# A change to a kernel

A Trainium2 kernel in raw Bass. Each change is traced through the code before it is run; then its result is given, and at the end why.

## The inputs

From the reference program:

~~~python
D_MODEL = 1024
BATCH = 1
SEQ = 512
DEPTH = 2
HEAD_DIM = 64
N_HEADS = D_MODEL // HEAD_DIM
SB_HEADS = N_HEADS // 2
NSA_HEADS = N_HEADS - SB_HEADS
NSA_KV_GROUPS = 2
FOX_HEADS = N_HEADS
CMP_LEN = 32
CMP_STRIDE = 16
SEL_LEN = 64
SEL_TOP = 16
WINDOW = 512
N_BRANCH = 3
Q_BLOCK = 128
ROPE_THETA = 500000.0
ROT_DIM = HEAD_DIM // 4
D_FF = 256 * ((8 * D_MODEL // 3 + 255) // 256)
CONV_WIDTH = 3
NORM_EPS = 1e-6
N_EVEN = (DEPTH + 1) // 2
N_ODD = DEPTH // 2
SB_W = SB_HEADS * HEAD_DIM
NSA_QW = NSA_HEADS * HEAD_DIM
NSA_KVW = NSA_KV_GROUPS * HEAD_DIM
EVEN_SPLITS = (SB_W, SB_W, SB_W, NSA_QW) + (NSA_KVW,) * 6 + (NSA_HEADS * N_BRANCH,)
EVEN_IN = sum(EVEN_SPLITS)
FOX_W = FOX_HEADS * HEAD_DIM
ODD_SPLITS = (FOX_W, FOX_W, FOX_W, FOX_HEADS)
ODD_IN = sum(ODD_SPLITS)
N_ATT_HEADS = 8
ATT_W = N_ATT_HEADS * HEAD_DIM
N_IDX_HEADS = 4
IDX_DIM = HEAD_DIM
INDEX_TOPK_MAX = 256
D_SSM = D_MODEL
SSM_HEAD_DIM = 64
N_SSM_HEADS = D_SSM // SSM_HEAD_DIM
N_GROUPS = 2
def setup_inputs(seed=0):
    out = dict(first_inputs(seed))
    for name, value in second_inputs(seed + 1).items():
        if name != "x":
            out[name + "_2"] = value
    return out
def setup_inputs(seed=0):
    import zlib
    import numpy as np
    out = dict(_drawn_inputs(seed))
    spreads = {}
    factors = {'attn_norm': 3.016,
     'ev_cmp_pos_k': 8.0,
     'ffn_conv_b': 3.983,
     'final_norm': 2.742,
     'b_ada_2': 2.801,
     'norm_g_2': 3.016,
     'conv_b_2': 8.0,
     'd_skip_2': 3.855,
     'ssm_norm_g_2': 4.88}
    for name, (base, spread) in spreads.items():
        noise = np.random.default_rng([zlib.crc32(name.encode()), seed]).standard_normal(out[name].shape)
        drawn = base * np.exp(spread * noise) if base else spread * noise
        out[name] = jnp.asarray(drawn.astype(out[name].dtype))
    for name, factor in factors.items():
        out[name] = (out[name] * factor).astype(out[name].dtype)
    return out
~~~

## The kernel

This version passes the check below. Parts that the changes do not touch are left out, as marked.

~~~python
from collections import namedtuple
from contextlib import ExitStack
import numpy as np
import concourse.bass as bass
from concourse import mybir
F32 = mybir.dt.float32
F32R = mybir.dt.float32r
BF16 = mybir.dt.bfloat16
ALU = mybir.AluOpType
ACT = mybir.ActivationFunctionType
AX = mybir.AxisListType
P = 128
D = 1024
KD = D // P
SEQ = 512
NT = SEQ // P
DH = 64
# ... lines 18 to 199 left out
        for _ in steps:
            pass
def spread(*counts):
    return [i for _, i in sorted(((step + 0.5) / n, i) for i, n in enumerate(counts) for step in range(n))]
# ... lines 204 to 242 left out
    def mark(self, key=None, n=1):
        self.count += n
        assert key is None or key not in self.at, key
        self.at[key] = self.count
        return self.sem, n
# ... lines 248 to 254 left out
    def take(self, pe, key, pool=ALL_BANKS):
        n = self.turn.get(pool, 0)
        self.turn[pool] = n + 1
        place = pool[n % len(pool)]
        if place in self.last:
            name, count = self.known["drained"][self.last[place]] if self.known else (next(iter(self.signals)), 1)
            pe.wait_ge(self.signals[name].sem, count)
        self.last[place] = key
        self.at[key] = place
        return self.places[place]
    def __getitem__(self, key):
        return self.places[self.known["at"][key] if self.known else 0]
    def drain(self, key, name):
        self.drained[key] = (name, self.signals[name].count)
SIGNALS = ["bank_filled", "act_made", "dve_made", "pool_made"]
def build(nc, ins, out, known=None, final=False):
# ... lines 271 to 278 left out
    with ExitStack() as ctx:
# ... lines 280 to 293 left out
        arena = sb("arena", [P, ARENA])
# ... lines 295 to 298 left out
        signals = {name: Signal(ctx.enter_context(nc.semaphore(name)), known and known["signals"][name], final)
                   for name in SIGNALS}
        filled, act_made, dve_made, pool_made = (signals[n] for n in SIGNALS)
        places = dict(enumerate(psum))
        places[NBANK] = last_bank
        banks = Banks(places, signals, known)
# ... lines 305 to 320 left out
        def cstb(name):
            o, w = CB[name]
            return cb[:, o:o + w]
# ... lines 324 to 326 left out
        class Area:
            def __init__(self, base=0):
                self.at = base
            def take(self, *shape):
                n = int(np.prod(shape))
                a = arena[:, self.at:min(self.at + n, ARENA)]
                self.at += n
                assert self.at <= ARENA, self.at
                if len(shape) == 2:
                    a = a.rearrange("p (a b) -> p a b", a=shape[0])
                elif len(shape) == 3:
                    a = a.rearrange("p (a b c) -> p a b c", a=shape[0], b=shape[1])
                return a
# ... lines 340 to 346 left out
            def take16(self, n):
                a = arena[:, self.at:self.at + n // 2].bitcast(BF16)
                self.at += n // 2
                return a
# ... lines 351 to 353 left out
        def mm(pe, *args, done=None, ends=None, **kw):
            i = pe.matmul(*args, **kw)
            if done is not None:
                i.then_inc(*filled.mark(done))
                if ends is not None:
                    filled.at["panel", ends] = filled.count
            elif ends is not None:
                i.then_inc(*filled.mark(("panel", ends)))
            return i
# ... lines 363 to 369 left out
        def tile_of(pe):
# ... lines 371 to 374 left out
            if kinds[panel] == "split":
                if j == 0:
                    pe.wait_ge(*(pool_made if panel in lo_on_pool else dve_made)["w_lo", panel])
# ... lines 378 to 407 left out
        def keep_up(eng, who, key, ahead=PARTS - 1):
# ... lines 409 to 412 left out
            while split_at[who] <= min(upto, len(splits) - 1):
# ... lines 414 to 425 left out
                elif (who == "pool") == (p in lo_on_pool):
                    eng.wait_ge(*act_made["w_hi", p])
                    eng.tensor_tensor(wparts[:, slot, 1, :, :], ring[:, p % RAW, :, :],
                                      wparts[:, slot, 0, :, :].bitcast(F32), ALU.subtract)\
                       .then_inc(*(pool_made if who == "pool" else dve_made).mark(("w_lo", p)))
# ... lines 431 to 454 left out
        def act_square(act, key, src, k, ring, waits, scale=1.0, depth=4):
            for w in waits:
                act.wait_ge(*w)
            if k >= depth:
                act.wait_ge(*pool_made[key, "sum", max(1, k - depth)])
            act.activation(ring[:, k % depth, :], src[:, k, :], ACT.Square, scale=scale)\
               .then_inc(*act_made.mark((key, "sq", k)))
        def pool_sum(pool, key, dst, ring, k, depth=4):
# ... lines 463 to 465 left out
            if k > 1:
                pool.wait_ge(*pool_made[key, "sum", k - 1])
            pool.tensor_tensor(dst, ring[:, 0, :] if k == 1 else dst, ring[:, k % depth, :], ALU.add)\
                .then_inc(*pool_made.mark((key, "sum", k)))
        def pe_by_token(pe, key, sums, weight, last):
            pe.wait_ge(*pool_made["means"])
            pe.wait_ge(*pool_made[last])
# ... lines 473 to 476 left out
        def dve_inverse(dve, key, r):
            dve.wait_ge(*filled[key, "ms"])
            dve.tensor_scalar(r, banks[key, "ms"][:, 0:NT], EPS, None, ALU.add).then_inc(*dve_made.mark((key, "eps")))
# ... lines 480 to 555 left out
        def softmax_maps(key, maps, Pb, PT, mx, sm, ready, two=ALL_BANKS, out=ALL_BANKS, dve_every=2):
# ... lines 557 to 619 left out
            def dve_part(dve):
                for i in range(M + 3):
# ... lines 622 to 645 left out
                    if i >= 3:
# ... lines 647 to 651 left out
                        if m["add"] is not None:
                            dve.wait_ge(*m["add"])
                            dve.scalar_tensor_tensor(out=m["out"], in0=o, scalar=sm(j), in1=m["out"], op0=ALU.mult,
                                                     op1=ALU.add).then_inc(*dve_made.mark((key, "out", j)))
# ... lines 656 to 707 left out
        def project(items, ready, rtmp, vt, table=None, vt_free=None, pool=ALL_BANKS, norm=None, first=False, summed=False):
# ... lines 709 to 749 left out
            def drained(eng, i):
# ... lines 751 to 765 left out
                if norm is None:
                    eng.activation(dst, src, ACT.Copy, scale=it.get("scale", 1.0)).then_inc(*made.mark(mark))
                else:
                    r = rstd[0:src.shape[0], norm.slot, :]
                    eng.scalar_tensor_tensor(out=dst, in0=src, scalar=it.get("scale", 1.0), in1=r, op0=ALU.mult,
                                             op1=ALU.mult).then_inc(*made.mark(mark))
# ... lines 772 to 878 left out
        def act_conv_start(act, key, n, cv, src, w, b):
            act.activation(cv, src, ACT.Identity, bias=b, scale=w).then_inc(*act_made.mark((key, "tap", n)))
# ... lines 881 to 889 left out
        def rope_parts(key, n, dst, table, width=SEQ, pool=ALL_BANKS, made=act_made):
# ... lines 891 to 896 left out
            def dve_part(dve, tmp):
# ... lines 898 to 903 left out
                dve.tensor_tensor(dst, dst, tmp, ALU.add).then_inc(*dve_made.mark((key, "roped", n)))
# ... lines 905 to 926 left out
        def pool_means(pool):
            pool.memset(mean_of[:, 0:1], 1.0 / D).then_inc(*pool_made.mark("mean_d"))
            pool.memset(mean_of[:, 1:2], 2.0 / D).then_inc(*pool_made.mark("means"))
# ... lines 930 to 952 left out
        def dve_x(dve):
# ... lines 954 to 958 left out
            dve.tensor_scalar(r, mean0, EPS, None, ALU.add).then_inc(*dve_made.mark(("h0", "eps")))
# ... lines 960 to 986 left out
        B = Area(A.at)
# ... lines 988 to 990 left out
        B = Area(A.at)
# ... lines 992 to 1093 left out
        def act_cmp(act):
            for qt in range(NT):
                act.wait_ge(*dve_made["csub", qt, 1])
                act.activation(cpx, cpx, ACT.Exp).then_inc(*act_made.mark(("cexp", qt)))
# ... lines 1098 to 1109 left out
        def dve_cmp(dve):
            for qt in range(NT):
# ... lines 1112 to 1130 left out
                dve.tensor_reduce(den, by_head(cpx), AX.X, ALU.add).then_inc(*dve_made.mark(("cden", qt)))
# ... lines 1132 to 1134 left out
                dve.tensor_tensor(den, den, dzero, ALU.add).then_inc(*dve_made.mark(("cd1", qt)))
# ... lines 1136 to 1194 left out
        for b in range(2):
            for qt in range(NT):
                for h in range(8):
# ... lines 1198 to 1200 left out
                    maps.append(dict(
# ... lines 1202 to 1208 left out
                        add=dve_made["cout", qt] if b == 0 else dve_made["nsa", "out", qt * 8 + h]))
# ... lines 1210 to 1216 left out
        def pe_sb(pe):
# ... lines 1218 to 1228 left out
            def sums(h, kt):
# ... lines 1230 to 1234 left out
                if not last:
# ... lines 1236 to 1238 left out
                    if not both:
                        pe.wait_ge(*pool_made["later", h, kt])
# ... lines 1241 to 1261 left out
        def act_sb(act):
            def head(h, kt):
# ... lines 1264 to 1268 left out
                act.activation(za[kt], za[kt], ACT.Exp, scale=-1.0).then_inc(*act_made.mark(("z2", h, kt)))
            def weights(h, kt):
# ... lines 1271 to 1273 left out
                act.activation(aa[kt], from_kt(banks["z", h, kt], kt), ACT.Exp).then_inc(*act_made.mark(("a", h, kt)))
# ... lines 1275 to 1313 left out
        def pool_sb(pool):
            for step in range(SB * STEPS + 4):
                h, r = divmod(step, STEPS)
                if h < SB and r == 4:
# ... lines 1318 to 1321 left out
                    pool.tensor_tensor(later1, sp[2][:, P:2 * P], sp[3], ALU.add).then_inc(*pool_made.mark(("later", h, 1)))
                    pool.wait_ge(*dve_made["sp", h, 1])
                    pool.tensor_tensor(later0[:, 0:P], sp[1][:, P:2 * P], sp[2][:, 0:P], ALU.add)\
                        .then_inc(*pool_made.mark(("later0", h)))
                    pool.wait_ge(*pool_made["later", h, 1])
                    pool.tensor_tensor(later0[:, P:2 * P], sp[1][:, 2 * P:3 * P], later1, ALU.add)\
                        .then_inc(*pool_made.mark(("later", h, 0)))
# ... lines 1329 to 1348 left out
        def ffn(layer, norm, nxt, arena_free):
            key = f"f{layer}"
            scale = rstd[:, norm.slot, :]
# ... lines 1352 to 1498 left out
        def act_f(act):
# ... lines 1500 to 1502 left out
            act.activation(lf[0:16, :], lf[0:16, :], ACT.Exp, scale=-1.0).then_inc(*act_made.mark("f2"))
# ... lines 1504 to 1596 left out
        def dve_xn(dve):
# ... lines 1598 to 1603 left out
            dve.tensor_scalar(r2, r2, EPS, None, ALU.add).then_inc(*dve_made.mark("ms2+"))
# ... lines 1605 to 1613 left out
        def pool_y(pool, k):
# ... lines 1615 to 1617 left out
            pool.tensor_tensor(xT[:, k, :], xT[:, k, :], rstd[:, 0, :], ALU.mult).then_inc(*pool_made.mark(("xn", "r", k)))
            pool.wait_ge(*pool_made["xn", "r", k])
            pool.tensor_scalar(xT[:, k, :], xT[:, k, :], col("final_norm", 0, k), None, ALU.mult)\
                .then_inc(*pool_made.mark(("xn", "y", k)))
        then(pe=pe_xn, act=act_xn, dve=dve_xn)
        ROPE32 = ("perm32", rot[:, 0, :], rot[:, 1, :])
        def block2(l, nxt, hfree, arena_free):
# ... lines 1625 to 1635 left out
            xbc = A.take(12, SEQ)
# ... lines 1637 to 1639 left out
            mask = A.take16(3 * SEQ)
# ... lines 1641 to 1649 left out
            PT = A.take(3, SEQ)
# ... lines 1651 to 1653 left out
            def act_vdw(act):
                act.wait_ge(*filled[K + "vdw", 0])
                bank = banks[K + "vdw", 0]
                act.activation(vt_wi[0:4, :], bank[96:100, :], ACT.Copy, scale=0.5).then_inc(*act_made.mark((K + "wi", "T", 0)))
                act.activation(vt_v[0:DH, :], bank[0:DH, :], ACT.Copy).then_inc(*act_made.mark((K + "v", "T", 0)))
            def dve_vdw(dve):
                dve.wait_ge(*filled[K + "vdw", 0])
                dve.wait_ge(*act_made[K + "v", "T", 0])
                dve.tensor_scalar(dts[0:16, 0, :], banks[K + "vdw", 0][DH:DH + 16, :], dtb, None, ALU.add)\
# ... lines 1663 to 1678 left out
            later = [item(K + "q", n, "rope", q[:, n, :], scale=SCALE) for n in range(4)]
# ... lines 1680 to 1684 left out
            def conv(chunks, silu_now, pool=ALL_BANKS):
                def pe_conv(pe):
                    for n in chunks:
                        linear = pe_linear_steps(pe, K + "xbc", n, hT, KD, None, pool)
                        for _ in range(3):
                            next(linear, None)
                            yield
                def silu(act, n):
                    act.wait_ge(*dve_made[K + "xbc", "taps", n, 2])
                    act.activation(xbc[:, n, :], xbc[:, n, :], ACT.Silu).then_inc(*act_made.mark((K + "xbc", "silu", n)))
                def act_conv(act):
                    for i, n in enumerate(chunks):
                        keep_up(act, "act", (K + "xbc", n))
# ... lines 1698 to 1701 left out
                        act_bank(act, (K + "xbc", n))
                        act_conv_start(act, K + "xbc", n, xbc[:, n, :], banks[K + "xbc", n][:, :], xw(3, n),
# ... lines 1704 to 1707 left out
                def dve_conv(dve):
                    for n in chunks:
                        keep_up(dve, "dve", (K + "xbc", n))
                        yield
                        yield
                        dve_conv_taps(dve, K + "xbc", n, xbc[:, n, :], banks[K + "xbc", n][:, :],
                                      [xw(2, n), xw(1, n), xw(0, n)])
                        banks.drain((K + "xbc", n), "dve_made")
                        yield
                def pool_conv(pool):
                    for n in chunks:
                        keep_up(pool, "pool", (K + "xbc", n))
# ... lines 1720 to 1723 left out
            def late_silu(act):
                for n in CONVS[EARLY:]:
                    act.wait_ge(*dve_made[K + "xbc", "taps", n, 2])
                    act.activation(xbc[:, n, :], xbc[:, n, :], ACT.Silu).then_inc(*act_made.mark((K + "xbc", "silu", n)))
# ... lines 1728 to 1731 left out
            def act_dt(act):
# ... lines 1733 to 1736 left out
                act.activation(t, t, ACT.Exp, scale=-1.0).then_inc(*act_made.mark(K + "d2"))
                act.wait_ge(*act_made[K + "d2"])
                act.activation(t, t, ACT.Ln, bias=1.0).then_inc(*act_made.mark(K + "d3"))
                act.activation(small[0:16, 160:161], col("a_log", l, 0, 16), ACT.Exp)\
                   .then_inc(*act_made.mark(K + "ea"))
                for t in range(NT):
                    s = slice(t * P, (t + 1) * P)
                    act.wait_ge(*dve_made[K + "acs", t])
                    act.activation(dts[0:16, 2, s], dts[0:16, 3, s], ACT.Exp, scale=-1.0,
                                   bias=dts[0:16, 3, t * P + P - 1:t * P + P]).then_inc(*act_made.mark((K + "ds", t)))
            def dve_dt_sums(dve):
                dt, t, acs = dts[0:16, 0, :], dts[0:16, 1, :], dts[0:16, 3, :]
                dve.wait_ge(*act_made[K + "ea"])
                dve.scalar_tensor_tensor(out=dt, in0=dt, scalar=0.0, in1=t, op0=ALU.max, op1=ALU.add)\
# ... lines 1751 to 1755 left out
                for c in range(NT):
                    s = slice(c * P, (c + 1) * P)
                    dve.tensor_tensor_scan(acs[:, s], cst("ones")[0:16, :], t[:, s], 0.0, ALU.mult, ALU.add)\
                       .then_inc(*dve_made.mark((K + "acs", c)))
            def pe_index(pe):
                pe.wait_ge(*dve_made[K + "kki", "roped", 0])
                pe.wait_ge(*act_made[K + "ki low"])
                for qt in range(1, NT):
                    W = (qt + 1) * P
                    for h in range(4):
                        r = slice(DH * (h % 2), DH * (h % 2) + DH)
                        bank = banks.take(pe, (K + "ix", qt, h), POOLS[1])
                        mm(pe, bank[:, 0:W], lhsT=qi[r, h // 2, qt * P:W], rhs=ki_of[h % 2][:, 0:W], start=True, stop=True,
                           done=(K + "ix", qt, h))
                        yield
            def act_index(act):
                for qt in range(1, NT):
                    W = (qt + 1) * P
                    for h in range(4):
# ... lines 1775 to 1778 left out
                        act.activation(relu[:, i % 2, 0:W], banks[K + "ix", qt, h][:, 0:W], ACT.Relu, scale=SCALE)\
# ... lines 1780 to 1782 left out
            def dve_index(dve):
                dve.wait_ge(*dve_made[K + "wi", "turned", 0])
                for qt in range(1, NT):
                    W = (qt + 1) * P
                    sc = score[:, qt - 1, 0:W]
                    for h in range(4):
# ... lines 1789 to 1793 left out
                        else:
                            dve.wait_ge(*dve_made[K + "sc", qt, h - 1])
                            j = dve.scalar_tensor_tensor(out=sc, in0=relu[:, i % 2, 0:W], scalar=w, in1=sc,
                                                         op0=ALU.mult, op1=ALU.add)
                        j.then_inc(*dve_made.mark((K + "sc", qt, h)))
                        yield
            def dve_top(dve):
                dve.wait_ge(*dve_made[K + "sc", NT - 1, 3])
                for qt in range(1, NT):
                    W = (qt + 1) * P
                    sc = score[:, qt - 1, 0:W]
                    dve.wait_ge(*pool_made[K + "adm", qt])
# ... lines 1806 to 1817 left out
            def pool_index(pool):
                for qt in range(1, NT):
                    for h in range(4):
                        if h == 3:
                            d = score[:, qt - 1, qt * P:(qt + 1) * P]
                            pool.wait_ge(*dve_made[K + "sc", qt, 3])
                            pool.affine_select(out=d, in_=d, compare_op=ALU.is_ge, fill=NEG, base=0,
                                               pattern=[[-1, P]], channel_multiplier=1)\
                                .then_inc(*pool_made.mark((K + "adm", qt)))
                        yield
            maps = []
            for qt in range(NT):
                for h in range(8):
                    r = slice(DH * (h % 2), DH * (h % 2) + DH)
                    W = (qt + 1) * P
                    if qt == 0:
                        ms = [(identb, cstb("causal"), 0, ())]
                    else:
                        ms = [(identb, mask[:, (qt - 1) * SEQ:(qt - 1) * SEQ + W], 0, (dve_made[K + "mask", qt],))]
                    maps.append(dict(qk=[(q[r, h // 2, qt * P:W], k_of[h % 2][:, 0:W])], width=W, masks=ms,
                                     v=lambda t: v[:, t, :], out=onat[:, qt, h * DH:(h + 1) * DH],
                                     gate=None, add=None))
            dsa = softmax_maps(K + "dsa", maps, Pb, PT, lambda i: small_cols(32, i), lambda i: small_cols(36, i, 6),
                               [dve_made[K + "v", "turned", 0], act_made[K + "k high"]], *POOLS[1:], dve_every=DSA_EVERY)
            bn = hv[:, 0:2, :].rearrange("p a (t w) -> p (a t) w", t=2)
            cbt = hv[:, 2:4, :]
            natd = rstd[:, 0, 0:192].rearrange("p (a t c) -> p a t c", a=3, t=NT)
            lastd = rstd[:, 0, 192:256].rearrange("p (a t) -> p a t", a=16)
            acs3 = rstd[:, 1, 0:256].bitcast(BF16)
            mid = rstd[0:16, 1, 256:512].bitcast(BF16)
            cd = small[:, 168:232].rearrange("p (h t) -> p h t", h=16)
            def pe_before(pe):
# ... lines 1850 to 1860 left out
                mm(pe, bank[:, 0:16 * NT], lhsT=cst("ones")[0:16, 0:P], rhs=lastd[0:16, :, :].rearrange("p a b -> p (a b)"),
                   start=True, stop=True, done=(K + "last", 0))
                yield
                for g in range(2):
                    pe.wait_ge(*act_made[K + "xbc", "silu", 8 + g])
                    pe.wait_ge(*act_made[K + "xbc", "silu", 10 + g])
                    bank = banks.take(pe, (K + "cb", g), POOLS[0])
                    for t in range(NT):
                        s = slice(t * P, (t + 1) * P)
                        mm(pe, bank[:, s], lhsT=xbc[:, 8 + g, s], rhs=xbc[:, 10 + g, s], start=True, stop=True,
# ... lines 1871 to 1873 left out
                    for t in range(NT):
                        s = slice(t * P, (t + 1) * P)
                        tp(pe, bank[:, s], xbc[:, 8 + g, s], ident, done=(K + "bn", g) if t == NT - 1 else None)
                    yield
            def act_before(act):
                acs, left = dts[0:16, 3, :], dts[0:16, 1, :]
                act.wait_ge(*pool_made[K + "zero"])
                act.activation(acs3[0:16, :], acs, ACT.Copy).then_inc(*act_made.mark((K + "part", 1)))
                yield
                act.wait_ge(*pool_made[K + "left", 0])
                act.activation(mid, left, ACT.Copy).then_inc(*act_made.mark((K + "part", 2)))
                act.activation(acs3[32:48, :], left, ACT.Copy).then_inc(*act_made.mark((K + "part", 3)))
                act.wait_ge(*filled[K + "last", 0])
                act.activation(cd.rearrange("p a b -> p (a b)"), banks[K + "last", 0][:, 0:16 * NT], ACT.Exp)\
# ... lines 1888 to 1890 left out
                act.wait_ge(*pool_made[K + "left", 1])
                act.activation(acs3[64:80, :], left, ACT.Copy).then_inc(*act_made.mark(K + "acs3"))
                act.wait_ge(*dve_made[K + "sc", NT - 1, 3])
                for g in range(2):
                    act.wait_ge(*filled[K + "cb", g])
                    act.activation(cbt[:, g, :], banks[K + "cb", g][:, :], ACT.Copy)\
# ... lines 1897 to 1905 left out
            def dve_before(dve):
                if l == 0:
                    dve.wait_ge(*pool_made["xn", "y", KD - 1])
                last = dts[0:16, 3, P - 1:SEQ:P].rearrange("p (a t) -> p a t", a=1).to_broadcast([16, 16, NT])
                dve.tensor_tensor(lastd[0:16, :, :], last,
                                  ident[0:16, 0:16].rearrange("p (h c) -> p h c", c=1).to_broadcast([16, 16, NT]),
# ... lines 1912 to 1918 left out
            def pool_before(pool):
# ... lines 1920 to 1922 left out
                pool.memset(acs3[0:96, :], 0.0).then_inc(*pool_made.mark(K + "zero"))
                pool.wait_ge(*act_made[K + "part", 1])
                pool.tensor_tensor(left, acs, acs3[0:16, :], ALU.subtract).then_inc(*pool_made.mark((K + "left", 0)))
                yield
                pool.wait_ge(*act_made[K + "part", 3])
                pool.tensor_tensor(left, left, mid, ALU.subtract).then_inc(*pool_made.mark((K + "left", 1)))
                yield
            def gates():
                def pe_gates(pe):
                    for n in range(4):
                        linear = pe_linear_steps(pe, K + "ga", n, hT, KD, None, POOLS[0])
                        for _ in range(3):
# ... lines 1935 to 1946 left out
                def dve_gates(dve):
                    for n in range(4):
                        keep_up(dve, "dve", (K + "ga", n))
                        for _ in range(3):
                            yield
                def pool_gates(pool):
                    for n in range(4):
                        keep_up(pool, "pool", (K + "ga", n))
                        for _ in range(3):
# ... lines 1956 to 1966 left out
            def pool_queries(pool):
                for i, _ in enumerate(queries_pool(pool)):
# ... lines 1969 to 1974 left out
            strands = (
                one_after_the_other(queries,
                                    (one_step(act_dt), one_step(lambda pe: None), one_step(dve_dt_sums)),
                                    early, woven(spread(3 * (12 - EARLY), 6), late, before), gates(), (late_silu,)),
                one_after_the_other((act_index, pe_index, dve_index, pool_index), (None, None, dve_top)),
                dsa)
            index_steps, rounds = 4 * (NT - 1), TOPK // 8
            first = 3 * len(later) + 2 + 3 * EARLY - index_steps
            order = [1, 0] * index_steps + spread(first, rounds)
            order += spread(3 * 5 + 4, rounds, 8) + spread(3 * 4 + 2, rounds, 8) + spread(3 * 2 + 1, 0, 19)
            then(alternate(order, *strands))
            def pe_ot(pe):
                pe.wait_ge(*dve_made[K + "dsa", "out", 31])
# ... lines 1988 to 1992 left out
            def dve_ot(dve):
                for k in range(4):
                    dve.wait_ge(*act_made[K + "ga", "silu", k])
                    dve.wait_ge(*filled[K + "ot", k])
                    dve.tensor_tensor(oT[:, k, :], oT[:, k, :], banks[K + "ot", k][:, :], ALU.mult)\
                       .then_inc(*dve_made.mark((K + "ot", k)))
                    banks.drain((K + "ot", k), "dve_made")
            then(pe=pe_ot, dve=dve_ot)
            A = Area(work)
# ... lines 2002 to 2008 stand in the diff
                for n in range(KD):
                    pe.wait_ge(*act_made[K + "xbc", "silu", n])
                for t in range(NT):
                    for half in range(2):
                        bank = banks.take(pe, (K + "xt", t, half))
                        for j in range(4):
                            tp(pe, bank[:, j * P:(j + 1) * P], xbc[:, half * 4 + j, t * P:(t + 1) * P], ident,
                               done=(K + "xt", t, half) if j == 3 else None)
                for g in range(2):
                    pe.wait_ge(*act_made[K + "bn", g])
                for t in range(NT - 1):
                    if t < FIRST:
                        pe_linear(pe, K + "z", t, hT, KD, None)
                    for g in range(2):
                        pe.wait_ge(*dve_made[K + "xds", t, g])
# ... lines 2024 to 2033 stand in the diff
                    for t in range(NT):
                        mm(pe, bank[:, t * P:(t + 1) * P], lhsT=acs3[0:96, t * P:(t + 1) * P],
                           rhs=cstb("sel")[0:96, h:h + 1].to_broadcast([96, P]), start=False, stop=False)
# ... lines 2037 to 2081 stand in the diff
                return natd[:, row, t, 8 * g:8 * g + 8].rearrange("p (h c) -> p h c", c=1).to_broadcast([P, 8, DH])
            def dve_ssd(dve):
                keep_up(dve, "dve", (K + "z", 0))
                for t in range(NT):
                    for g in range(2):
                        dve.wait_ge(*filled[K + "xt", t, g])
                        d = xd[:, t, g * 512:(g + 1) * 512].rearrange("p (h c) -> p h c", h=8)
                        dve.tensor_tensor(d, banks[K + "xt", t, g][:, :].rearrange("p (h c) -> p h c", h=8),
                                          heads_of(None, t, g, 0), ALU.mult).then_inc(*dve_made.mark((K + "xd", t, g)))
                        banks.drain((K + "xt", t, g), "dve_made")
                for t in range(NT - 1):
                    if t < FIRST:
                        keep_up(dve, "dve", (K + "z", t))
                    for g in range(2):
                        d = xd[:, t, g * 512:(g + 1) * 512].rearrange("p (h c) -> p h c", h=8)
                        dve.wait_ge(*dve_made[K + "xd", t, g])
                        if t:
                            dve.wait_ge(*filled[K + "st", t - 1, g])
                        dve.tensor_tensor(xds[:, g, :].rearrange("p (h c) -> p h c", h=8), d, heads_of(None, t, g, 2),
                                          ALU.mult).then_inc(*dve_made.mark((K + "xds", t, g)))
                    for g in range(2):
                        dst = st[:, t, g * 512:(g + 1) * 512]
                        bank = banks[K + "st", t, g][:, :]
                        if t == 0:
                            dve.wait_ge(*filled[K + "st", t, g])
                            dve.tensor_copy(dst, bank).then_inc(*dve_made.mark((K + "st", t, g)))
                        else:
                            dve.wait_ge(*act_made[K + "cd"])
                            dve.wait_ge(*dve_made[K + "st", t - 1, g])
                            prev = st[:, t - 1, g * 512:(g + 1) * 512].rearrange("p (h c) -> p h c", h=8)
                            decay = cd[:, 8 * g:8 * g + 8, t:t + 1].to_broadcast([P, 8, DH])
                            dve.tensor_tensor(dst.rearrange("p (h c) -> p h c", h=8), prev, decay, ALU.mult)\
                               .then_inc(*dve_made.mark((K + "std", t, g)))
                            dve.wait_ge(*dve_made[K + "std", t, g])
                            dve.wait_ge(*filled[K + "st", t, g])
                            dve.tensor_tensor(dst, dst, bank, ALU.add).then_inc(*dve_made.mark((K + "st", t, g)))
                        banks.drain((K + "st", t, g), "dve_made")
                for g in range(2):
# ... lines 2120 to 2126 stand in the diff
                        if c:
# ... lines 2128 to 2145 stand in the diff
            mg = A.take_r(2, KD, SEQ)
            sq2 = Area().take(KD, SEQ)
            ys_hi = Area(xbc_at).take_r(KD, SEQ)
            ys_lo = Area().take_r(KD, SEQ)
            oa = Area(xbc_at + KD * SEQ).take_r(4, SEQ), Area(oT_at).take_r(4, SEQ)
            gn = K + "gn"
            def pe_group(pe, g):
                pe_by_token(pe, (gn, g), rstd[:, g, :], 1, (gn, "sum", 4 * g + 3))
            def pe_spread(pe, g):
                pe_all_partitions(pe, (gn, g), rstd[:, g, :], (NBANK,))
# ... lines 2156 to 2160 left out
            def pool_gate(pool):
                for k in range(KD):
# ... lines 2163 to 2165 left out
                    if j > 1:
                        pool.wait_ge(*pool_made[gn, "sum", k - 1])
                    if j:
                        pool.tensor_tensor(dst, sq2[:, k - 1, :] if j == 1 else dst, sq2[:, k, :], ALU.add)\
                            .then_inc(*pool_made.mark((gn, "sum", k)))
            def act_gate(act):
                act.wait_ge(*filled[K + "y", KD - 1])
                for i in range(KD):
                    if i >= 3:
                        act_bank(act, (K + "z", i))
                        act.wait_ge(*dve_made[K + "gated", i - 3])
                    src = sil[:, i % 3, :] if i < FIRST else banks[K + "z", i][:, :]
                    act.activation(sil[:, i % 3, :], src, ACT.Silu).then_inc(*act_made.mark((K + "sil", i)))
                    if i >= FIRST:
                        banks.drain((K + "z", i), "act_made")
                    if i < 4:
                        act_hi(act, oa[0][:, i, :], oT[:, i, :], (K + "oa", i))
                    act.wait_ge(*dve_made[K + "gated", i])
                    act.activation(sq2[:, i, :], xbc[:, i, :], ACT.Square).then_inc(*act_made.mark((K + "gn", "sq", i)))
            def dve_gate(dve):
                dve.wait_ge(*filled[K + "y", KD - 1])
# ... lines 2187 to 2193 stand in the diff
                        dve_lo(dve, oa[0][:, i, :], oa[1][:, i, :], oT[:, i, :], (K + "oa", i))
            then(pe=pe_gate, act=act_gate, dve=dve_gate, pool=pool_gate)
            AHEAD = {0: "ya", 4: "gla"}
            def root_of(g):
                return roots[:, NT * g:NT * g + NT]
            def act_gn(act):
                for k in range(KD):
                    if k in AHEAD:
                        keep_up(act, "act", (K + AHEAD[k], 0))
                    if k == 0:
# ... lines 2204 to 2207 left out
            def dve_gn(dve):
                for k in range(KD):
# ... lines 2210 to 2219 left out
                    dve.scalar_tensor_tensor(out=hv[:, k % 4, :], in0=xbc[:, k, :], scalar=col("ssm_g", l, k),
# ... lines 2221 to 2242 left out
            def act_merge(act):
                for n in range(0, KD, 2):
                    for m in (n, n + 1):
                        keep_up(act, "act", (K + "ya", m))
                    for m in (n, n + 1):
# ... lines 2248 to 2255 left out
                        act.wait_ge(*pool_made[K + "mg", m])
                        act_hi(act, mg[:, 0, m, :], sg[:, m % 2, 0, :], (K + "mg", m))
            def dve_merge(dve):
                for n in range(0, KD, 2):
                    for m in (n, n + 1):
                        keep_up(dve, "dve", (K + "ya", m))
                    for m in (n, n + 1):
# ... lines 2263 to 2269 left out
                        dve.wait_ge(*pool_made[K + "mg", m])
                        dve_lo(dve, mg[:, 0, m, :], mg[:, 1, m, :], sg[:, m % 2, 0, :], (K + "mg", m))
            def pool_merge(pool):
                for n in range(KD):
                    for j in range(2):
                        pool.wait_ge(*dve_made[K + "tg", n, j])
                    pool.tensor_tensor(sg[:, n % 2, 0, :], sg[:, n % 2, 0, :], sg[:, n % 2, 1, :], ALU.add)\
                        .then_inc(*pool_made.mark((K + "mg", n)))
# ... lines 2278 to 2285 left out
        y_nat = A.take(NT, D)
        r_fin = roots[:, 0:NT]
        LAST = slice((KD - 1) * P, D)
        def pe_out(pe):
# ... lines 2290 to 2299 left out
            for key, src, made in (("first", rstd[:, 0, :], pool_made["fin", "sum", KD - 2]),
# ... lines 2301 to 2303 left out
                for t in range(NT):
                    mm(pe, bank[:, t:t + 1], lhsT=src[:, t * P:(t + 1) * P], rhs=mean_of[:, 0:1], start=True, stop=True,
                       done=(key, "ms") if t == NT - 1 else None)
            turn(KD - 1)
        def act_out(act):
            for n in range(KD):
                keep_up(act, "act", ("L1out", n))
                act_square(act, "fin", xT, n, hv, [dve_made["L1out", "x", n]])
                act.activation(xg[:, n, :], xT[:, n, :], ACT.Copy, scale=col("final_g", 0, n))\
# ... lines 2313 to 2316 left out
            for t in range(2):
                act.activation(y_nat[:, t, 0:LAST.start], y_nat[:, t, 0:LAST.start], ACT.Copy, scale=r_fin[:, t:t + 1])\
                   .then_inc(*act_made.mark(("y", t)))
        def dve_out(dve):
# ... lines 2321 to 2325 left out
            for n in range(KD):
                dve_bank(dve, ("L1out", n))
                x = xT[:, n, :]
                dve.scalar_tensor_tensor(out=x, in0=banks["L1out", n][:, :], scalar=mod[:, 40 + n:41 + n], in1=x,
                                         op0=ALU.mult, op1=ALU.add).then_inc(*dve_made.mark(("L1out", "x", n)))
# ... lines 2331 to 2335 left out
            dve.tensor_scalar(first, banks["first", "ms"][:, 0:NT], EPS, None, ALU.add).then_inc(*dve_made.mark("first"))
# ... lines 2337 to 2339 left out
            dve.tensor_tensor(r_fin, first, banks["fin", "ms"][:, 0:NT], ALU.add).then_inc(*dve_made.mark(("fin", "eps")))
# ... lines 2341 to 2345 left out
            dve.tensor_tensor(y_nat[:, :, LAST], banks["back", KD - 1][:, :].rearrange("p (t c) -> p t c", t=NT),
                              r_fin.rearrange("p (t c) -> p t c", c=1).to_broadcast([P, NT, P]), ALU.mult)\
# ... lines 2348 to 2360 left out
        def _(sp):
            for t in range(NT):
                sp.dma_start(x_nat[:, t, :], x_in[t * P:(t + 1) * P, :]).then_inc(x_landed[t], 16)
            for i in range(n_panels):
                if i >= RAW:
                    old = i - RAW
                    kind = kinds[old]
                    lo_made = pool_made if old in lo_on_pool else dve_made
# ... lines 2369 to 2383 left out
        def _(act):
# ... lines 2385 to 2389 left out
        def _(pe):
# ... lines 2391 to 2393 left out
        def _(dve):
# ... lines 2395 to 2397 left out
        def _(pool):
# ... lines 2399 to 2403 left out
def pack_stream(inputs):
# ... lines 2405 to 2407 left out
    for t, (name, layer, row, cols) in enumerate(tiles):
# ... lines 2409 to 2413 left out
        elif cols[-1] - cols[0] == len(cols) - 1:
# ... lines 2415 to 2447 left out
def kernel(**inputs):
# ... lines 2449 to 2455 left out
    def program(known, final=False):
# ... lines 2457 to 2459 left out
        out = nc.dram_tensor("out_dram", (SEQ, D), F32, kind="ExternalOutput").ap()
        return nc, build(nc, ins, out, known, final)
    _, known = program(None)
    _, known = program(known)
    nc, _ = program(known, final=True)
    r = run(nc, [{n + "_dram": a for n, a in arrays.items()}], core_ids=[0])
    return np.asarray(r.results[0]["out_dram"]).reshape(1, SEQ, D)
~~~

## The check

Each version is built for the chip and then run in the instruction-level simulator with its race detector on. The run must end, and the outputs must be finite and agree with the reference within bounds. A version can fail by a data race, a semaphore race, a deadlock, NaN or inf, wrong values, a read of memory that it has not written, or a refusal by the build. The simulator fills memory that was never written with NaN and refuses most reads of bytes that still belong to an earlier tile. The race detector takes semaphore waits and drains, with what follows from them, as order. Queue order serves between TensorE's matmuls and transposes, except in the row-tile case below; on another engine it does not order a compute instruction's write after an earlier compute instruction's read, whatever the distance. It also counts as data races, when nothing orders them, two engines on one PSUM bank and 32-partition quadrant, reads included; two matmuls from different row tiles of one tiling mode into one bank and quadrant; and two Pool instructions in which different Q7 cores both read or both write the same 16 partitions, the cores being counted from each operand's start partition. A wait on an engine's compute instruction covers its earlier compute instructions. Most reads of SBUF or PSUM bytes last written under another tensor's name are refused, padding included.

## Change 1, to the kernel above

~~~diff
--- before.py
+++ after.py
@@ -2002,7 +2002,9 @@
             xd = A.take(NT, D)
             st = A.take(3, D)
             B = Area()
-            xds, eb, dg, ce = (B.take(2, SEQ) for _ in range(4))
+            eb, dg = B.take(2, SEQ), B.take(4, SEQ)
+            xds = dg[:, 2:4, :]
+            selpair = B.take16(D)
             sil = Area(gate_at).take(3, SEQ)
             FIRST = 3
             def pe_ssd(pe):
@@ -2024,10 +2026,11 @@
                         bank = banks.take(pe, (K + "st", t, g))
                         mm(pe, bank[:, :], lhsT=bn[:, t, g * P:(g + 1) * P], rhs=xds[:, g, :], start=True, stop=True,
                            done=(K + "st", t, g))
+                def spread_pair(c):
+                    bank = banks.take(pe, (K + "bc", c))
+                    mm(pe, bank[:, :], lhsT=selpair[0:96, c * P:(c + 1) * P], rhs=acs3[0:96, :],
+                       start=True, stop=True, done=(K + "bc", c))
                 def spread(h):
-                    bank = banks.take(pe, (K + "bc", h))
-                    mm(pe, bank[:, :], lhsT=cstb("selneg")[0:96, h:h + 1].to_broadcast([96, P]), rhs=acs3[0:96, :],
-                       start=True, stop=True, done=(K + "bc", h))
                     bank = banks.take(pe, (K + "seg", h))
                     mm(pe, bank[:, :], lhsT=cstb("selneg")[0:96, h:h + 1].to_broadcast([96, P]), rhs=acs3[0:96, :],
                        start=True, stop=False)
@@ -2037,45 +2040,50 @@
                         mm(pe, bank[:, t * P:(t + 1) * P], lhsT=identb, rhs=cstb("later"), start=False, stop=t == NT - 1,
                            done=(K + "seg", h) if t == NT - 1 else None)
                 pe.wait_ge(*act_made[K + "acs3"])
-                spread(0)
-                spread(1)
-                pe.wait_ge(*dve_made[K + "st", NT - 2, 1])
                 for c in range(KD):
-                    heads = 2 * c, 2 * c + 1
+                    if c == 0:
+                        pe.wait_ge(*pool_made[K + "selpair"])
+                        spread_pair(0)
+                        spread(0)
+                        spread(1)
+                        pe.wait_ge(*dve_made[K + "st", NT - 2, 1])
+                    if c + 1 < KD:
+                        spread_pair(c + 1)
+                        spread(2 * c + 2)
+                        spread(2 * c + 3)
+                    bank = banks.take(pe, (K + "yo", c))
+                    for t in range(1, NT):
+                        s = slice(t * P, (t + 1) * P)
+                        mm(pe, bank[:, s], lhsT=st[:, t - 1, c * P:(c + 1) * P], rhs=xbc[:, 10 + c // 4, s], start=True,
+                           stop=True, done=(K + "yo", c) if t == NT - 1 else None)
                     bank = banks.take(pe, (K + "y", c))
-                    for h in heads:
+                    for h in (2 * c, 2 * c + 1):
+                        r = slice(DH * (h % 2), DH * (h % 2) + DH)
                         pe.wait_ge(*dve_made[K + "g", h])
-                        pe.wait_ge(*pool_made[K + "ce", h])
-                    for t in range(NT):
-                        s = slice(t * P, (t + 1) * P)
-                        for h in heads:
-                            r = slice(DH * (h % 2), DH * (h % 2) + DH)
-                            mm(pe, bank[r, s], lhsT=xd[:, t, h * DH:(h + 1) * DH], rhs=dg[:, h % 2, s], start=True,
-                               stop=(t == 0), skip_group_check=True)
-                        for h in heads if t else ():
-                            r = slice(DH * (h % 2), DH * (h % 2) + DH)
-                            mm(pe, bank[r, s], lhsT=st[:, t - 1, h * DH:(h + 1) * DH], rhs=ce[:, h % 2, s],
-                               start=False, stop=True, skip_group_check=True,
+                        for t in range(NT):
+                            s = slice(t * P, (t + 1) * P)
+                            mm(pe, bank[r, s], lhsT=xd[:, t, h * DH:(h + 1) * DH], rhs=dg[:, h % 4, s], start=True, stop=True,
                                done=(K + "y", c) if t == NT - 1 and h % 2 else None)
-                    for h in (2 * c + 2, 2 * c + 3):
-                        if h < 16:
-                            spread(h)
             def act_ssd(act):
                 for n in range(FIRST):
                     act_bank(act, (K + "z", n))
                     act.activation(sil[:, n, :], banks[K + "z", n][:, :], ACT.Copy).then_inc(*act_made.mark((K + "z raw", n)))
                     banks.drain((K + "z", n), "act_made")
                 for h in range(16):
-                    act.wait_ge(*filled[K + "bc", h])
-                    if h >= 2:
-                        act.wait_ge(*pool_made[K + "ce", h - 2])
-                    act.activation(eb[:, h % 2, :], banks[K + "bc", h][:, :], ACT.Exp, scale=-1.0)\
-                       .then_inc(*act_made.mark((K + "eb", h)))
-                    banks.drain((K + "bc", h), "act_made")
+                    c = h // 2
+                    if h % 2 == 0:
+                        act.wait_ge(*filled[K + "bc", c])
+                        if c >= 2:
+                            act.wait_ge(*pool_made[K + "y", c - 2])
+                        act.activation(eb[:, c % 2, P:SEQ], banks[K + "bc", c][:, P:SEQ], ACT.Exp, scale=-1.0)\
+                           .then_inc(*act_made.mark((K + "eb", c)))
+                        banks.drain((K + "bc", c), "act_made")
                     act.wait_ge(*filled[K + "seg", h])
-                    if h >= 2:
-                        act.wait_ge(*filled[K + "y", (h - 2) // 2])
-                    act.activation(dg[:, h % 2, :], banks[K + "seg", h][:, :], ACT.Exp, scale=-1.0)\
+                    if h >= 4:
+                        act.wait_ge(*filled[K + "y", c - 2])
+                    elif h >= 2:
+                        act.wait_ge(*filled[K + "st", NT - 2, 1])
+                    act.activation(dg[:, h % 4, :], banks[K + "seg", h][:, :], ACT.Exp, scale=-1.0)\
                        .then_inc(*act_made.mark((K + "dg", h)))
                     banks.drain((K + "seg", h), "act_made")
             def heads_of(a, t, g, row):
@@ -2120,7 +2128,7 @@
                     dve.wait_ge(*act_made[K + "cb", g])
                 for h in range(16):
                     dve.wait_ge(*act_made[K + "dg", h])
-                    dve.tensor_tensor(dg[:, h % 2, :], dg[:, h % 2, :], cbt[:, h // 8, :], ALU.mult)\
+                    dve.tensor_tensor(dg[:, h % 4, :], dg[:, h % 4, :], cbt[:, h // 8, :], ALU.mult)\
                        .then_inc(*dve_made.mark((K + "g", h)))
                     if h % 2:
                         c = h // 2
@@ -2128,18 +2136,25 @@
                             drain_y(dve, c - 1)
                 drain_y(dve, KD - 1)
             def drain_y(dve, c):
+                dve.wait_ge(*filled[K + "yo", c])
+                dve.wait_ge(*act_made[K + "eb", c])
+                dve.tensor_tensor(eb[:, c % 2, P:SEQ], banks[K + "yo", c][:, P:SEQ], eb[:, c % 2, P:SEQ], ALU.mult)\
+                   .then_inc(*dve_made.mark((K + "yo", c)))
+                banks.drain((K + "yo", c), "dve_made")
                 dve.wait_ge(*filled[K + "y", c])
                 dve.scalar_tensor_tensor(out=xbc[:, c, :], in0=xbc[:, c, :], scalar=col("d_skip", l, c),
                                          in1=banks[K + "y", c][:, :], op0=ALU.mult, op1=ALU.add)\
-                   .then_inc(*dve_made.mark((K + "y", c)))
+                   .then_inc(*dve_made.mark((K + "yd", c)))
                 banks.drain((K + "y", c), "dve_made")
             def pool_ssd(pool):
-                for h in range(16):
-                    pool.wait_ge(*act_made[K + "eb", h])
-                    if h >= 2:
-                        pool.wait_ge(*filled[K + "y", (h - 2) // 2])
-                    pool.tensor_tensor(ce[:, h % 2, :], eb[:, h % 2, :], xbc[:, 10 + h // 8, :], ALU.mult)\
-                       .then_inc(*pool_made.mark((K + "ce", h)))
+                pool.wait_ge(*dve_made[K + "dsa", "out", 31])
+                pool.tensor_copy(selpair[0:96, :].rearrange("p (h w) -> p h w", w=DH),
+                                 cstb("selneg")[0:96, 0:16].rearrange("p (h w) -> p h w", w=1).to_broadcast([96, 16, DH]))\
+                    .then_inc(*pool_made.mark(K + "selpair"))
+                for c in range(KD):
+                    pool.wait_ge(*dve_made[K + "yd", c])
+                    pool.tensor_tensor(xbc[:, c, P:SEQ], xbc[:, c, P:SEQ], eb[:, c % 2, P:SEQ], ALU.add)\
+                        .then_inc(*pool_made.mark((K + "y", c)))
             then(pe=pe_ssd, act=act_ssd, dve=dve_ssd, pool=pool_ssd)
             A = Area(gate_at)
             sg = A.take(2, 2, SEQ)
@@ -2187,7 +2202,7 @@
                 for i in range(KD):
                     keep_up(dve, "dve", (K + "z", i))
                     dve.wait_ge(*act_made[K + "sil", i])
-                    dve.wait_ge(*dve_made[K + "y", i])
+                    dve.wait_ge(*pool_made[K + "y", i])
                     d = xbc[:, i, :]
                     dve.tensor_tensor(d, d, sil[:, i % 3, :], ALU.mult).then_inc(*dve_made.mark((K + "gated", i)))
                     if i < 4:
~~~

### Trace

1. Hunks in order.
   - Allocation: `eb` is floats 0–1023 of the arena, `dg` is 1024–3071 (four slots), `xds` aliases `dg[:, 2:4, :]` (2048–3071), and `selpair` is bf16 at 3072–3583. `ce` is gone.
   - PE: a new `spread_pair(c)` fills bank `("bc", c)` once per pair, and `spread(h)` keeps only `seg`. The loop runs one pair ahead, a new bank `("yo", c)` holds state times C, and `y` keeps only the `xd`·`dg` product. The wait on `pool_made[K + "ce", h]` goes.
   - ACT: one `eb` per pair on columns 128–511, gated by `pool_made[K + "y", c - 2]`; `dg` slot is `h % 4`.
   - DVE: `dg` slot `h % 4`; `drain_y` multiplies `yo` into `eb`, then adds `y` into `xbc` under key `"yd"`.
   - Pool: builds `selpair`, then adds `eb` into `xbc` under `pool_made[K + "y", c]`.
   - Gate: DVE waits on `pool_made[K + "y", i]` instead of `dve_made`.

2. Space and shapes. The old four takes used 4·1024 = 4096 floats; the new ones use 1024 + 2048 + 512 = 3584, so space is smaller. `selpair[0:96, :]` viewed as (16, 64) receives column h of `selneg` repeated 64 times. Slice c·128..c·128+127 therefore covers heads 2c and 2c+1, 64 columns each, matching the `y` rows `r`. The copy is bf16 SBUF to SBUF on Pool, which is legal there.

3. Is the `xds` alias safe? DVE writes `xds` for t = 0..2 and PE reads it in the `st` matmuls, the last being `("st", 2, 1)`. ACT's first writes to slots 2 and 3 are at h = 2 and 3, under `act.wait_ge(*filled[K + "st", NT - 2, 1])`. NT−2 = 2, so the last reader and, through it, every `xds` write are covered. Slots 0 and 1 do not overlap `xds`.

4. Reuse of `dg`. At h = 4, c = 2, ACT waits for `filled[K + "y", 0]`, marked on head 1, t = 3, after the matmuls that read slots 0 and 1. At h = 15, c = 7, it waits for `y` 5, which read heads 10 and 11, slots 2 and 3; slot 15 % 4 = 3 was last head 11. The rotation holds.

5. PSUM and deadlock. Takes run bc0, seg0, seg1, bc1, seg2, seg3, yo0, y0, bc2, seg4, seg5, yo1, y1, bc3. The number of banks is in left-out lines. With seven, bc3 reuses yo0's bank, drained in `drain_y(0)`. That follows g3 and needs yo0 and y0, both issued before bc3. ACT `eb` 2 needs Pool `y` 0, which needs DVE `yd` 0, which needs g2, g3 and y0, all earlier on PE. seg7 reuses bc2's bank, and that drain closes the same way. With six banks, y1 reuses yo0's, still after y0. No cycle appears.

6. Accumulation. `yo` and `y` each use `start=True, stop=True` on disjoint columns, and the two heads of `y` write partitions 0–63 and 64–127. Nothing accumulates across matmuls, so the bit clearing of a first matmul, which by the Trainium skill's PSUM page clears bits and not data, destroys nothing. Columns 0–127 of `yo` are neither written nor read, as the DVE reads `P:SEQ`.

7. `eb` inside the phase. ACT writes `eb` slot c % 2; DVE waits for it and multiplies in place; Pool waits for `dve_made[K + "yd", c]`, which covers the earlier `yo` multiply. ACT rewrites the slot at c ≥ 2 only after Pool `y` c−2. At the last trips, ACT's `eb` 6 waits for Pool `y` 4 and `eb` 7 for Pool `y` 5. No line in this phase waits for Pool `y` 6 or 7.

8. Who overwrites `eb` next? `sq2 = Area().take(KD, SEQ)` also starts at float 0, so `sq2[:, 0, :]` is floats 0–511, exactly `eb[:, 0, :]`, and `sq2[:, 1, :]` is `eb[:, 1, :]`. The writer is ACT in `act_gate`: `act.activation(sq2[:, i, :], xbc[:, i, :], ACT.Square)`. Its waits at i = 0 are `filled[K + "y", KD - 1]` and `dve_made[K + "gated", 0]`.

   Pool `y` 6 reads `eb[:, 0, P:SEQ]`; Pool `y` 7 reads slot 1. Does anything put `y` 6 before the ACT write at i = 0?
   - `filled[K + "y", 7]` comes from PE, and PE now waits on Pool only for `selpair` in this phase. Before the change PE waited for every `ce`, so this wait covered Pool's last `eb` read; the removed wait took that order away.
   - `gated` 0 waits for `sil` 0 and for `pool_made[K + "y", 0]`, the first Pool add only. DVE's own earlier instructions reach `yd` 7, which starts Pool `y` 7 but does not follow it.
   - `keep_up(dve, "dve", (K + "z", 0))` repeats a call from `dve_ssd`, and the printed DVE split waits on ACT's `w_hi`, not Pool.
   - ACT's earlier knowledge of Pool stops at `y` 5.

   So Pool's `y` 6 read of floats 128–511 and ACT's `sq2[:, 0, :]` write are unordered. Likewise at i = 1, `gated` 1 brings Pool `y` 1, and Pool `y` 7's read of slot 1 is unordered with `sq2[:, 1, :]`.

9. Could `then` be a barrier? Its body is left out. The explicit cross-phase waits, such as `act.wait_ge(*filled[K + "y", KD - 1])` opening `act_gate`, show phases ordered by semaphores. `pool_gate`'s hidden lines run after `pool_ssd` on Pool and cannot delay ACT's i = 0 write through any printed wait.

10. The gate's `xbc` accesses: DVE `gated` i waits for Pool `y` i, which is the right count for tile i, so the data path closes. `selpair` is written after `dsa out 31`; what earlier occupied floats 3072–3583, and whether `pe_ot` reads there, is in left-out lines. This stays open.

11. Weighing. The arithmetic, aliasing of `xds` and bank order hold. The fault is a write after read on `eb`'s bytes: ACT's `sq2` 0 and 1 against Pool's last two adds. It does not depend on timing, since the detector asks for an ordering chain and none is printed. In practice Pool probably finishes close to that time, so values might even be right. A data race is the expected first failure.

Verdict before the run: it fails with a data race (chance of passing: 10 in 100).

### Result

The version failed with a data race.

~~~text
RaceCondition: Single-core race (core 0)
WRITE(arena) without proper synchronization with prior op READ(arena) which is Pool instruction #118, but this WRITE is only synchronized with Pool instructions through #117.
Prior Instruction I-24337 :  PL TensorTensor wait:S[dve_made]>=1746 out=[dt.float32@arena_set+7568:[[22976, 128], [1, 384]]] in=[dt.float32@arena_set+7568:[[22976, 128], [1, 384]], dt.float32@arena_set+128:[[22976, 128], [1, 384]]] op=AluOpType.add  update:S[pool_made]++1
Current Instruction I-3641 : ACT Activation wait:S[dve_made]>=1749 out=[dt.float32@arena_set:[[22976, 128], [1, 512]]] in=[dt.float32@arena_set+4368:[[22976, 128], [1, 512]], 0, 1, 0] func=ActivationFunctionType.Square  update:S[act_made]++1
~~~

## Trying a fix

Step 8 found it: Pool #118 is the add for `y` 6, reading `eb` slot 0 at arena+128; ACT's `Square` writes `sq2[:, 0, :]` at arena+0, covered only through #117. With `eb` and `sq2` both left starting at float 0, the repair must order Pool `y` 6 and 7 before `sq2` 0 and 1.

~~~diff
--- before.py
+++ after.py
@@ -2197,4 +2197,6 @@
                         act_hi(act, oa[0][:, i, :], oT[:, i, :], (K + "oa", i))
                     act.wait_ge(*dve_made[K + "gated", i])
+                    if i < 2:
+                        act.wait_ge(*pool_made[K + "y", KD - 2 + i])
                     act.activation(sq2[:, i, :], xbc[:, i, :], ACT.Square).then_inc(*act_made.mark((K + "gn", "sq", i)))
             def dve_gate(dve):
~~~

Pool `y` 6 and `y` 7 are now waited for before the two squares that cover the `eb` slots. Both adds need only work of the earlier phase, so no cycle appears. The `dg` and `selpair` bytes under later `sq2` tiles are last read by PE before `filled[K + "y", KD - 1]`. What remains is a second race in left-out lines, or an effect on values; neither is indicated by the printed lines. Chance of passing: 86 in 100.

The patched version passed the check.

The run confirms that the two waits order Pool's adds before the squares; it does not test the second wait alone, and the patched version was not run on a chip. The patch cures the fault and keeps the change whole. ACT's first square can no longer run ahead of the add for `y` 6, nor its second ahead of the add for `y` 7, and ACT's work behind each square follows it. One wait for `y` 7 where `act_gate` opens would also serve, but would hold `sil` 0 back too.

## Why change 1 failed

The deciding rule comes from the check: a write to bytes that another engine has read must be ordered after the last read by semaphore waits or drains, and a wait for an earlier trip of that reader does not supply this order. Before the change, PE's waits for every `ce` carried Pool's reads of `eb` into `filled[K + "y", KD - 1]`. A chip can be harmed: the Trainium skill's overview calls unsynchronised access to one memory by independent engines a real hazard.

The trace in hindsight. The forecast before the first run was right, and step 8 decided it, down to "stops at `y` 5". One sentence of it, "PE now waits on Pool only for `selpair` in this phase", is unproven: `tile_of` can wait on `pool_made` for a `w_lo` panel, and whether it does for `z` is left out. Those calls precede the pair loop, so the finding stands. Step 9 rested on the hidden body of `then`; the failing run shows no barrier ordered this pair. The second pair, `y` 7 with slice 1, is not named by the message; the patched version orders both. Step 5's bank count and step 10's earlier owner of `selpair`'s bytes also rested on left-out lines, and the passing run reported nothing there.

To carry over. When a change moves a scratch buffer's last reader to another engine or drops waits on that engine, find the next writer of the same arena bytes and check that waits or drains, directly or through other engines, put it after the last reader, not just after an earlier trip of it.
